# A change to a kernel

A Trainium2 kernel in raw Bass. Each change is traced through the code before it is run; then its result is given, and at the end why.

## The inputs

From the reference program:

~~~python
D_MODEL = 1024
BATCH = 1
SEQ = 1024
DEPTH = 1
GRID_W = 64
CTX_LEN = 256
D_MIX = D_MODEL
HG_WIDTH = D_MIX // 2
HG_HEAD_DIM = 128
HG_HEADS = HG_WIDTH // HG_HEAD_DIM
HG_EXPAND = 128
HG_KDIM = HG_HEADS * HG_EXPAND
POOL_WIDTH = D_MIX - HG_WIDTH
POOL_WINDOWS = (2, 4, 8, 16)
POOL_GROUP = POOL_WIDTH // len(POOL_WINDOWS)
IN_COLS = 2 * HG_KDIM + HG_KDIM + 2 * HG_WIDTH + POOL_WIDTH
CHUNK = 64
N_EXPERTS = 32
TOP_K = 4
D_FF = D_MODEL
SWIGLU_LIMIT = 7.0
SWIGLU_ALPHA = 1.702
MOE_BLOCK = 128
EPS = 1e-6
kernel_name = "hybrid_hgrn2_pool_moe_dit_block"
_drawn_inputs = setup_inputs
def setup_inputs(seed: int = 0) -> dict:
    key = jax.random.key(seed)
    ks = jax.random.split(key, 26)
    L, D, E, F = DEPTH, D_MODEL, N_EXPERTS, D_FF
    nrm = lambda k, s, sc: jax.random.normal(k, s, jnp.float32) * sc
    return {
        "x": nrm(ks[0], (BATCH, SEQ, D), 1.0),
        "c": nrm(ks[1], (BATCH, D), 1.0),
        "ctx": nrm(ks[2], (BATCH, CTX_LEN, D), 1.0),
        "c_ctx": nrm(ks[3], (D,), 1.0),
        "w_ada": nrm(ks[4], (L, D, 6 * D), 0.5 / math.sqrt(D)),
        "b_ada": nrm(ks[5], (L, 6 * D), 0.02),
        "g_pre_mix": 1.0 + nrm(ks[6], (L, D), 0.02),
        "g_post_mix": 1.0 + nrm(ks[7], (L, D), 0.02),
        "g_pre_ffn": 1.0 + nrm(ks[8], (L, D), 0.02),
        "g_post_ffn": 1.0 + nrm(ks[9], (L, D), 0.02),
        "w_in": nrm(ks[10], (L, D, IN_COLS), 1.0 / math.sqrt(D)),
        "w_out": nrm(ks[11], (L, D_MIX, D), 1.0 / math.sqrt(D_MIX)),
        "hgrn_lb_logits": nrm(ks[12], (L + 1, 2, HG_KDIM), 0.1),
        "hgrn_norm": 1.0 + nrm(ks[13], (L, HG_WIDTH), 0.02),
        "pool_w": nrm(ks[14], (L, len(POOL_WINDOWS), POOL_GROUP, POOL_GROUP), 1.0 / math.sqrt(POOL_GROUP)),
        "pool_scale": 1.0 + nrm(ks[15], (L, POOL_WIDTH), 0.1),
        "w_router": nrm(ks[16], (L, D, E), 1.0 / math.sqrt(D)),
        "b_router": nrm(ks[17], (L, E), 0.01),
        "w_gate": nrm(ks[18], (L, E, D, F), 1.0 / math.sqrt(D)),
        "b_gate": nrm(ks[19], (L, E, F), 0.01),
        "w_up": nrm(ks[20], (L, E, D, F), 1.0 / math.sqrt(D)),
        "b_up": nrm(ks[21], (L, E, F), 0.01),
        "w_down": nrm(ks[22], (L, E, F, D), 1.0 / math.sqrt(F)),
        "b_down": nrm(ks[23], (L, E, D), 0.01),
    }
def setup_inputs(seed=0):
    import zlib
    import numpy as np
    out = dict(_drawn_inputs(seed))
    spreads = {}
    factors = {'ctx': 6.955,
     'c_ctx': 8.0,
     'g_pre_mix': 3.838,
     'g_post_mix': 3.349,
     'g_post_ffn': 8.0,
     'hgrn_lb_logits': 8.0,
     'hgrn_norm': 5.713,
     'b_router': 3.001,
     'b_gate': 8.0,
     'b_up': 8.0,
     'b_down': 8.0}
    for name, (base, spread) in spreads.items():
        noise = np.random.default_rng([zlib.crc32(name.encode()), seed]).standard_normal(out[name].shape)
        drawn = base * np.exp(spread * noise) if base else spread * noise
        out[name] = __import__('jax').numpy.asarray(drawn.astype(out[name].dtype))
    for name, factor in factors.items():
        out[name] = (out[name] * factor).astype(out[name].dtype)
    return out
~~~

## The kernel

This version passes the check below. Parts that the changes do not touch are left out, as marked.

~~~python
import itertools
from contextlib import ExitStack
import concourse.bass as bass
from concourse import mybir
ALU = mybir.AluOpType
ACT = mybir.ActivationFunctionType
AX_X = mybir.AxisListType.X
F32 = mybir.dt.float32
BF16 = mybir.dt.bfloat16
U32 = mybir.dt.uint32
I32 = mybir.dt.int32
P = 128
# ... lines 13 to 16 left out
TOP_K = 4
# ... lines 18 to 21 left out
BLOCK = 128
GROUP = 32
GROUPS = BLOCK // GROUP
def hybrid_block_kernel(nc, x, c, ctx_tok, c_ctx, w_ada, b_ada, g_pre_mix, g_post_mix, g_pre_ffn,
                        g_post_ffn, w_in, w_out, lb_logits, hgrn_norm, pool_w, pool_scale, w_router,
                        b_router, w_gate, b_gate, w_up, b_up, w_down, b_down, out):
    SEQ, D = x.shape[1], x.shape[2]
    CTX = ctx_tok.shape[1]
    KT = D // P
# ... lines 31 to 34 left out
    NE = w_router.shape[2]
# ... lines 36 to 38 left out
    ITEMS = NE + TOP_K * SEQ // BLOCK - 1
    NTAB = ITEMS + 5
# ... lines 41 to 43 left out
    with ExitStack() as st:
# ... lines 45 to 60 left out
        slot_dram = nc.dram_tensor("slot_rows", [GROUP * NCOL, 2], I32).ap()
# ... lines 62 to 79 left out
        Kd = [r("k_fwd", TOK)[:], r("k_bwd", TOK)[:]]
        Fd = [r("f_fwd", TOK)[:], r("f_bwd", TOK)[:]]
        q_s, o_tok = r("q_sig", SEQ), r("o_tok", TL, P)
        r = region(108, 132)
        sig_f, sig_k = [None, None], [None, None]
        for d in range(2):
            sig_f[d], sig_k[d] = r(f"sig_f{d}", TOK), r(f"sig_nf{d}", TOK)
        q_raw = r("q_raw", SEQ)
        r = region(165, 191)
        states = [r("s_fwd", TL + 1, P), r("s_bwd", TL + 1, P)]
        k_mix = r("k_mix", SEQ)
        kT_sb = [k_mix[:, 0:512], k_mix[:, 512:1024]]
        att, v_tok, sig_g = r("att", TL, P), r("v_tok", NT, P), r("sig_g", TL, P)
        pw_sb = region(191, 193)("pw_sb", NG, P)
        wo_sb = region(0, 32)("w_out", KT, D)
        x1 = region(108, 140)("x1", TL, D)
        r = region(141, 165)
        hx2T = [r("hx2T0", KT, P), r("hx2T1", KT, P)]
        xn_t = [r("xn0", D), r("xn1", D)]
        gain = [None, r("gain_ffn", D)]
        gain[0] = r("gain_mix", D)
        bias_rows = region(185, 187)("bias_rows", 2, QUARTER)
        biasT = region(191, 193)("bias_t", 2 * KT, NE)
        wide_t = region(177, 181)("wide_t", D)
        b_dn = region(173, 177)("b_dn", D, parts=NE)
        wT = region(161, 165)("wT", TL, P, parts=NE)
        r = region(149, 157)
        y0_sb = [r(f"y0_{b}", HALF) for b in range(4)]
        r = region(181, 185)
        y0_sb += [r(f"y0_{b}", HALF) for b in range(4, 6)]
# ... lines 110 to 116 stand in the diff
        cnt, end_e, is_it = r("cnt", NE), r("end_e", NE), r("is_it", NE)
        by_e = r("by_e", 3, NE)
        of_it, tab_it, first_it = r("of_it", 3), r("tab_it", 3), r("first_it", 2)
        tab_diag = r("tab_diag", 3, NTAB)
        r = region(165, 173)
        of_j = r("of_j", TOP_K, NE)
        oh_j = r("oh_j", TL, TOP_K, NE)
        logit, w_full = r("logit", TL, NE), r("w_full", TL, NE)
        mask_bf, cum_bf = r("mask_bf", TL, NE, dt=BF16), r("cum_bf", TL, NE, dt=BF16)
        r = region(187, 189)
        top_v, top_f = r("top_v", TL, 8), r("top_f", TL, TOP_K)
        top_i, w_sum = r("top_i", TL, 8, dt=U32), r("w_sum", TL)
        w_route = r("w_route", TL, TOP_K)
        w_j = r("w_j", TOP_K, NE)
        r = region(189, 191)
        many, of_e = r("many", NE, TL), r("of_e", 3, NE)
        slot_at, slot_row = r("slot_at", TL, TOP_K, dt=U32), r("slot_row", TL, TOP_K, 2, dt=I32)
        mask_f, pos_f = r("mask_f", NE), r("pos_f", TOP_K)
        r = region(0, 64)
        w_gu = r("w_gu_e", 2, KT, D)
        w_dn = region(72, 104)("w_down_e", KT, D)
        y_all = region(0, 32)("y_all", TL, D)
        r = region(141, 149)
        xg, xr = r("xg", GROUPS, QUARTER), r("xr", GROUPS, KT, GROUP)
        r = region(149, 157)
        hT, yrow = r("hT", GROUPS, KT, GROUP), r("yrow", D)
        sig_t = region(161, 165)("sig_t", GROUPS, KT, GROUP)
        xT = region(177, 181)("xT", KT, BLOCK)
        guT = region(181, 189)("gu_t", GROUPS, 2, KT, GROUP)
        r = region(189, 191)
# ... lines 147 to 162 left out
        idx_g, idx_s = r("idx_g", GROUPS, dt=I32), r("idx_s", 1, dt=I32)
        base_row, row_q, base_f = r("base_row", GROUPS, dt=I32), r("row_q", GROUPS), r("base_f", GROUPS)
# ... lines 165 to 316 left out
        xn2_out, y_in = [sem(f"xn2_out{k}") for k in range(2)], [sem(f"y_in{t}") for t in range(TL)]
        logit_psum = sem("logit_psum")
        top_diff, top_exp, mask_ready, cum_ready, pos_psum = (
            sem(n) for n in ("top_diff", "top_exp", "mask_ready", "cum_ready", "pos_psum"))
        diag_tab, tab_psum, tables, logit_read = (sem(n) for n in ("diag_tab", "tab_psum", "tables", "logit_read"))
        gu_in, dn_in = [[sem(f"{m}_in{k}") for k in range(KT)] for m in ("gu", "dn")]
        slot_read, slots_found, slots_begun, slots_put, slots_in = (
            sem(n) for n in ("slot_read", "slots_found", "slots_begun", "slots_put", "slots_in"))
        row_tab_made, gidx_made, sidx_made = sem("row_tab_made"), sem("gidx_made"), sem("sidx_made")
        xg_in, xr_ready, xT_ready = sem("xg_in"), sem("xr_ready"), sem("xT_ready")
        gu_used, gate_ready, gu_evac, sig_ready = (sem(n) for n in ("gu_used", "gate_ready", "gu_evac", "sig_ready"))
        hT_ready, d_used, yr_ready = sem("hT_ready"), sem("d_used"), sem("yr_ready")
        w_full_ready, wT_psum, wT_ready, y0_psum, y0_ready = (
            sem(n) for n in ("w_full_ready", "wT_psum", "wT_ready", "y0_psum", "y0_ready"))
        b_dn_in, y0_out = sem("b_dn_in"), [sem(f"y0_out{b}") for b in range(len(y0_sb))]
        y_added = sem("y_added")
        fin_sq, fin_scaled, fin_dve, fin_pool, out_done = (
            sem(n) for n in ("fin_sq", "fin_scaled", "fin_dve", "fin_pool", "out_done"))
        Y_ZERO = 1
        W_GATE, W_UP, W_DOWN = (w[0].rearrange("e (k p) n -> e p k n", p=P) for w in (w_gate, w_up, w_down))
        def y0_buffer(n):
            return n % len(y0_sb), n // len(y0_sb)
        def rows_begun(eng, bs):
            for b in bs:
                eng.wait_ge(y0_out[b], 16 * sum(y0_buffer(n)[0] == b for n in range(2 * TL)))
        def last_item(eng):
            return eng.value_load(int_n[0:1, 0:1], min_val=NE - 1, max_val=ITEMS - 1)
        def item_before_last(eng):
            return eng.value_load(int_n[0:1, 1:2], min_val=NE - 2, max_val=ITEMS - 2)
        def item_expert(eng, m):
# ... lines 347 to 358 stand in the diff
            return w[bass.ds(e, 1), :, k, :].rearrange("o p n -> p (o n)")
        def apart(eng):
            eng.sem_inc(passed, 1)
        def cols(w):
            return w[0].rearrange("(k p) n -> p k n", p=P)
        def chunk_is_used(eng, n):
            eng.wait_ge(proj_psum, chunks[n][1])
        block = st.enter_context(nc.Block())
        @block.sync
        def _(sp):
            def ring_load(n):
                at = 0
                for w, col, width in chunks[n][0]:
                    sp.dma_start(ring[homes[n]][:, :, at:at + width],
                                 cols(w)[:, :, col:col + width]).then_inc(ring_in[homes[n]], 16)
                    at += width
            for k, (t0, nt, _) in enumerate(XPARTS):
                src = x[0] if t0 < TL else ctx_tok[0]
                lo = t0 % TL * P
                sp.dma_start(x_all[:, t0:t0 + nt, :], src[lo:lo + nt * P, :].rearrange("(t p) d -> p t d", p=P)
                             ).then_inc(x_in[k], 16)
            for n in range(KT):
                ring_load(n)
            for n in range(KT, KT + 2):
                ring_load(n)
            for n in range(KT):
                sp.dma_start(wr_sb[n % 4 * GROUP:(n % 4 + 1) * GROUP, n // 4:KT:2, :],
                             w_router[0, n * P:(n + 1) * P, :].rearrange("(q f) e -> f q e", f=GROUP)
                             ).then_inc(misc_in, 16)
            sp.dma_start(br_sb[:], b_router).then_inc(misc_in, 16)
            sp.wait_ge(consts, 3)
            sp.dma_start(pw_sb[:], pool_w[0].rearrange("g c d -> c g d")).then_inc(misc_in, 16)
            for n in range(KT + 2, len(chunks)):
                chunk_is_used(sp, chunk_before(n))
                ring_load(n)
            sp.wait_ge(proj_psum, last_hx)
            for k in range(KT):
                sp.dma_start(wo_sb[:, k, :], w_out[0, k * P:(k + 1) * P, :]).then_inc(wo_in, 16)
            sp.wait_ge(qk_ready, 16 * (HEADS - 1) + 2)
            sp.wait_ge(diag_psum, 2 * HEADS)
            sp.wait_ge(box_used, NG)
            sp.dma_start(x1[:], x[0].rearrange("(t p) d -> p t d", p=P)).then_inc(x1_in, 16)
            sp.wait_ge(o_psum, 2 * HEADS)
            for m, b in enumerate((b_gate, b_up)):
                rows = b[0].rearrange("e (b j f) -> j e b f", j=4, f=GROUP)
                for j in range(4):
                    sp.dma_start(bias_rows[j * NE:(j + 1) * NE, m, :].rearrange("e (b f) -> e b f", f=GROUP),
# ... lines 406 to 411 stand in the diff
                sp.dma_start(xn_dram[t * P:(t + 1) * P, :], xn_t[t % 2][:]).then_inc(xn2_out[t % 2], 16)
            sp.wait_ge(yx_psum, TL)
            sp.dma_start(b_dn[:], b_down[0]).then_inc(b_dn_in, 16)
            for k in range(KT):
                sp.dma_start(w_gu[:, 0, k, :], W_GATE[0, :, k, :]).then_inc(gu_in[k], 16)
                sp.dma_start(w_gu[:, 1, k, :], W_UP[0, :, k, :]).then_inc(gu_in[k], 16)
            sp.wait_ge(slots_put, 16 * TL * TOP_K)
            for j in range(4):
                sp.dma_start(slot_tab[j * GROUP:(j + 1) * GROUP].rearrange("i c v -> i (c v)"), slot_rows
                             ).then_inc(slots_in, 16)
            sp.wait_ge(tables, 1)
            n_last = last_item(sp)
            with sp.Fori(0, NE - 1) as e:
                last = last_item_of(sp, e)
                for k in range(KT):
                    sp.wait_ge(gu_used, last * KT + (k + 1))
                    sp.dma_start(w_gu[:, 0, k, :], rows_of(W_GATE, e + 1, k)).then_inc(gu_in[k], 16)
                    sp.dma_start(w_gu[:, 1, k, :], rows_of(W_UP, e + 1, k)).then_inc(gu_in[k], 16)
            sp.wait_ge(y_added, n_last * 16 + 16 * (Y_ZERO + 1))
            for t in range(TL):
                sp.dma_start(y_all[:, t, :], y_dram[t * P:(t + 1) * P, :]).then_inc(y_in[t], 16)
            for t in range(TL):
                if t in FIN_POOL:
                    sp.wait_ge(fin_pool, FIN_POOL.index(t) + 1)
                else:
                    sp.wait_ge(fin_dve, sum(u not in FIN_POOL for u in range(t + 1)))
                sp.dma_start(out[0, t * P:(t + 1) * P, :], x1[:, t, :]).then_inc(out_done, 16)
            sp.wait_ge(out_done, 16 * TL)
        @block.gpsimd
        def _(pool):
            count = [0]
            def link(ins):
                count[0] += 1
                ins.then_inc(pool_chain, 1)
                pool.wait_ge(pool_chain, count[0])
# ... lines 447 to 456 left out
            pool.sem_inc(consts, 1)
# ... lines 458 to 474 left out
            for n, tabl in ((GRID_W, cnt_c), (GRID_H, cnt_r)):
                link(G.iota(cnt_t[:, 0:n], pattern=[[1, n]], base=0, channel_multiplier=0,
                            allow_small_or_imprecise_dtypes=True))
                for g, w in enumerate(WINDOWS):
                    link(G.tensor_scalar(tabl[:, g, :], cnt_t[:, 0:n], float(w // 2), float(n), ALU.add, ALU.min))
                    link(G.tensor_scalar(cnt_l[:, 0:n], cnt_t[:, 0:n], float(-(w // 2)), 0.0, ALU.add, ALU.max))
# ... lines 481 to 489 left out
            for q in (3, 2, 1):
                link(G.affine_select(out=row_q[:], in_=row_q[:], compare_op=ALU.is_ge, fill=float(q - 1),
                                     base=-GROUP * q, pattern=[[0, GROUPS]], channel_multiplier=1))
            link(G.iota(spare[:], pattern=[[0, 1]], base=SEQ, channel_multiplier=1,
                        allow_small_or_imprecise_dtypes=True))
            link(G.iota(base_f[:], pattern=[[4 * GROUP, GROUPS]], base=4 * SEQ, channel_multiplier=4,
                        allow_small_or_imprecise_dtypes=True))
            link(G.tensor_scalar(row_q[:], row_q[:], float(1 - 4 * GROUP), None, ALU.mult))
            link(G.tensor_tensor(base_f[:], base_f[:], row_q[:], ALU.add))
            link(G.tensor_copy(base_row[:], base_f[:]))
            pool.sem_inc(consts, 1)
# ... lines 501 to 504 left out
            pool.dma_start(slot_rows, box[0][0:GROUP, 0:2 * NCOL].bitcast(I32)).then_inc(slots_begun, 16)
            pool.wait_ge(slots_begun, 32)
            def put_slots(t):
                pool.wait_ge(slots_found, t + 1)
                for j in range(TOP_K):
                    G.indirect_dma_start(slot_dram, bass.IndirectOffsetOnAxis(ap=slot_at[:, t, j:j + 1], axis=0),
                                         slot_row[:, t, j, :], None).then_inc(slots_put, 16)
            def spread_weights(t):
                link(G.tensor_tensor(w_j[:], oh_j[:, t], slot_row[:, t, :, 1:2].bitcast(F32).to_broadcast([P, TOP_K, NE]),
                                     ALU.mult))
                link(G.tensor_tensor(w_j[:, 0:2, :], w_j[:, 0:2, :], w_j[:, 2:4, :], ALU.add))
                G.tensor_tensor(w_full[:, t, :], w_j[:, 0, :], w_j[:, 1, :], ALU.add).then_inc(w_full_ready, 1)
                pool.wait_ge(w_full_ready, t + 1)
            for t in range(TL):
                put_slots(t)
                spread_weights(t)
            for k in range(2):
                pool.wait_ge(xn2_out[k], 16 * TL // 2)
            pool.wait_ge(slots_in, 16 * 4)
            pool.wait_ge(tables, 1)
            n_last = last_item(pool)
            def gather_begun(m):
                if not (isinstance(m, int) and m < 1):
                    pool.wait_ge(xr_ready, m)
                    apart(pool)
                col = item_column(pool, m)
                G.tensor_tensor(idx_g[:], slot_tab[:, bass.ds(col, GROUPS), 0:1].rearrange("p s o -> p (s o)"),
                                base_row[:], ALU.add).then_inc(gidx_made, 1)
                pool.wait_ge(gidx_made, m + 1)
                apart(pool)
            def gather(g):
                G.indirect_dma_start(xg[:, g, :], None, xn_quarters,
                                     bass.IndirectOffsetOnAxis(ap=idx_g[:, g:g + 1].bitcast(U32), axis=0)
                                     ).then_inc(xg_in, 16)
            def scatter(m):
                col = item_column(pool, m)
                pool.wait_ge(y_added, m * 16 + 16 * Y_ZERO)
# ... lines 542 to 548 stand in the diff
            for m in range(4):
                gather_begun(m)
                for g in range(GROUPS):
                    gather(g)
            pool.wait_ge(row_tab_made, 1)
            rows_begun(pool, range(len(y0_sb)))
            n_before = item_before_last(pool)
            with pool.Fori(0, n_before) as i:
                gather_begun(i + 4)
                for g in range(GROUPS):
                    gather(g)
                scatter(i)
            scatter(n_before)
            scatter(n_last)
            pool.wait_ge(xg_in, n_last * (16 * GROUPS) + 3 * 16 * GROUPS)
            for t in FIN_POOL:
                pool.wait_ge(fin_scaled, t + 1)
                G.tensor_tensor(x1[:, t, :], x1[:, t, :], y_all[:, t, :], ALU.add).then_inc(fin_pool, 1)
        @block.scalar
        def _(act):
            A = nc.scalar
            count = [0]
            def link(ins):
                count[0] += 1
                ins.then_inc(act_chain, 1)
                act.wait_ge(act_chain, count[0])
            def root(n, lo, hi):
                act.wait_ge(var_ready, n + 1)
                A.activation(rs_s[:, lo:hi], rs_v[:, lo:hi], ACT.Sqrt).then_inc(root_ready, 1)
            for row, n, src in ((V_BADA, 48, b_ada), (V_GPM, KT, g_pre_mix), (V_GQM, KT, g_post_mix),
# ... lines 579 to 760 left out
            weights_turned(4, 4)
            for t in range(4, TL):
                first_rows(t)
            def rows_scaled(m):
                act.wait_ge(xr_ready, m + 1)
                if not (isinstance(m, int) and m < 1):
                    act.wait_ge(gu_used, m * KT)
                    apart(act)
                for k in range(KT):
                    last = A.activation(xT[:, k, :].rearrange("p (g i) -> p g i", i=GROUP), xr[:, :, k, :],
                                        ACT.Identity, bias=fm[:, 1, k:k + 1], scale=fm[:, 0, k:k + 1])
                last.then_inc(xT_ready, 1)
            def sigmoid(m):
                act.wait_ge(gate_ready, m + 1)
                A.activation(sig_t[:].rearrange("p g b i -> p g (b i)"),
                             guT[:, :, 0].rearrange("p g b i -> p g (b i)"), ACT.Sigmoid, scale=SWIGLU_ALPHA
                             ).then_inc(sig_ready, 1)
            def weighted_rows(m):
                col = item_column(act, m)
                act.wait_ge(d_used, m * KT + KT)
                act.wait_ge(y_added, m * 16 + 16 * Y_ZERO)
                apart(act)
                for g in range(GROUPS):
                    for j in range(4):
                        js = slice(j * GROUP, (j + 1) * GROUP)
                        last = A.activation(yrow[g * GROUP:(g + 1) * GROUP, j * QUARTER:(j + 1) * QUARTER],
                                            ps[js, 4 + g // 2, g % 2 * QUARTER:(g % 2 + 1) * QUARTER], ACT.Copy,
                                            scale=slot_tab[js, bass.ds(col + g, 1), 1:2].bitcast(F32).rearrange(
                                                "p o s -> p (o s)"))
                last.then_inc(yr_ready, 1)
# ... lines 791 to 796 stand in the diff
            rows_begun(act, range(2, 4))
            with act.Fori(0, n_last) as i:
                e = item_expert(act, i + 1)
                rows_scaled(i + 2)
                sigmoid(i + 1)
                for k in range(KT):
                    act.wait_ge(d_used, i * KT + (k + 1))
# ... lines 804 to 809 stand in the diff
                    act.wait_ge(y_in[t], 16)
                    A.activation(wide_t[:], y_all[:, t, :], ACT.Square, accum_out=ssq[:, t:t + 1]).then_inc(fin_sq, 1)
                    act.wait_ge(fin_sq, t + 1)
                root(ROOT_YX + 2 * TL + g, lo, hi)
        @block.vector
        def _(dve):
            V = nc.vector
            count = [0]
            def link(ins):
                count[0] += 1
                ins.then_inc(dve_chain, 1)
                dve.wait_ge(dve_chain, count[0])
            n_root = [0]
            def rsqrt(n, lo, hi, width):
                n = n_root[0]
                n_root[0] += 1
                c_ = slice(lo, hi)
                V.tensor_scalar(rs_v[:, c_], ssq[:, c_], 1.0 / width, EPS, ALU.mult, ALU.add).then_inc(var_ready, 1)
                dve.wait_ge(root_ready, n + 1)
                link(V.reciprocal(rs_s[:, c_], rs_s[:, c_]))
                link(V.tensor_tensor(rs_t[:, c_], rs_s[:, c_], rs_s[:, c_], ALU.mult))
                link(V.tensor_tensor(rs_t[:, c_], rs_t[:, c_], rs_v[:, c_], ALU.mult))
                link(V.tensor_scalar(rs_t[:, c_], rs_t[:, c_], -0.5, 1.5, ALU.mult, ALU.add))
                link(V.tensor_tensor(rstd[:, c_], rs_s[:, c_], rs_t[:, c_], ALU.mult))
            dve.wait_ge(vec_psum, 1)
            V.tensor_copy(vecT[:], ps[:, 7, 0:120]).then_inc(vec_sb, 1)
            dve.wait_ge(vec_sb, 1)
            V.tensor_tensor(lbd[:], vecT[:, V_LB:V_LB + 2 * HEADS], vecT[:, V_LB + 2 * HEADS:V_LB + 4 * HEADS],
                            ALU.subtract).then_inc(lb_diff, 1)
            dve.wait_ge(cond_sig, 1)
# ... lines 840 to 898 left out
            def box_means(g):
# ... lines 900 to 941 left out
                dve.sem_inc(box_used, 1)
# ... lines 943 to 1073 left out
                dve.wait_ge(sq_done, len(XPARTS) + 2 + 2 * t)
                rsqrt(ROOT_YX + 1 + 2 * t, 0, 1, D)
                if t >= 2:
                    dve.wait_ge(xn2_out[t % 2], 16 * (t // 2))
                    dve.wait_ge(xt2_psum, t - 1)
                V.tensor_scalar(xn_t[t % 2][:].rearrange("p (q b f) -> p q b f", q=4, f=GROUP),
                                x1[:, t, :].rearrange("p (b q f) -> p q b f", q=4, f=GROUP), rstd[:, 0:1], None,
                                ALU.mult).then_inc(xn2_ready, 1)
                if t >= 2:
                    choose(t - 2)
                if t >= 3:
                    place(t - 3)
            choose(TL - 2)
            place(TL - 3)
            choose(TL - 1)
            place(TL - 2)
            place(TL - 1)
            link(V.tensor_copy(cnt[:], ps[:, 0, TL * NE:(TL + 1) * NE]))
            link(V.tensor_tensor(many[:], cnt[:].unsqueeze(2).to_broadcast([P, NE, TL]),
                                 slot_const[:, :, 1].unsqueeze(1).to_broadcast([P, NE, TL]), ALU.is_gt))
            link(V.tensor_reduce(out=by_e[:, 1, :], in_=many[:], axis=AX_X, op=ALU.add))
            link(V.tensor_scalar(by_e[:, 1, :], by_e[:, 1, :], 1.0, None, ALU.max))
            link(V.tensor_tensor_scan(end_e[:], ones[:, 0:NE], by_e[:, 1, :], 0.0, ALU.mult, ALU.add))
            link(V.tensor_tensor(by_e[:, 0, :], end_e[:], by_e[:, 1, :], ALU.subtract))
            link(V.scalar_tensor_tensor(out=is_it[:], in0=by_e[:, 1, :], scalar=float(-BLOCK), in1=cnt[:],
                                        op0=ALU.mult, op1=ALU.add))
            link(V.tensor_scalar(by_e[:, 2, :], is_it[:], float(-GROUP), None, ALU.is_le))
            for q in (2, 3):
                link(V.scalar_tensor_tensor(out=by_e[:, 2, :], in0=is_it[:], scalar=float(-q * GROUP),
                                            in1=by_e[:, 2, :], op0=ALU.is_le, op1=ALU.add))
# ... lines 1104 to 1109 stand in the diff
            link(V.tensor_tensor(of_e[:], by_e[:], is_it[:].unsqueeze(1).to_broadcast([P, 3, NE]), ALU.mult))
            link(V.tensor_reduce(out=of_it[:], in_=of_e[:], axis=AX_X, op=ALU.add))
            link(V.tensor_scalar(of_it[:, 0:1], of_it[:, 0:1], -1.0, item, ALU.mult, ALU.add))
            link(V.tensor_scalar(first_it[:, 0:1], of_it[:, 0:1], 0.0, None, ALU.is_equal))
            link(V.tensor_tensor(of_it[:, 1:3], of_it[:, 1:3], first_it[:, 0:1].to_broadcast([P, 2]), ALU.mult))
# ... lines 1115 to 1144 stand in the diff
                                ps[:, 2 * half:2 * half + 2, :].rearrange("p a n -> p (a n)")).then_inc(gu_evac, 1)
                dve.wait_ge(gu_evac, m * 2 + 2)
                both = guT[:].rearrange("p g w b i -> p g (w b) i")
                g, u = (guT[:, :, w].rearrange("p g b i -> p g (b i)") for w in range(2))
                lk(V.tensor_tensor(both, both, biasT[:, :, bass.ds(e, 1)].unsqueeze(1).to_broadcast(
                    [P, GROUPS, 2 * KT, GROUP]), ALU.add))
                V.tensor_scalar(g, g, SWIGLU_LIMIT, None, ALU.min).then_inc(gate_ready, 1)
                lk(V.tensor_scalar(u, u, SWIGLU_LIMIT, -SWIGLU_LIMIT, ALU.min, ALU.max))
                dve.wait_ge(gate_ready, m + 1)
                lk(V.scalar_tensor_tensor(out=u, in0=u, scalar=1.0, in1=g, op0=ALU.add, op1=ALU.mult))
                dve.wait_ge(sig_ready, m + 1)
                if not (isinstance(m, int) and m < 1):
                    dve.wait_ge(d_used, m * KT)
                    apart(dve)
                V.tensor_tensor(hT[:].rearrange("p g b i -> p g (b i)"), u,
                                sig_t[:].rearrange("p g b i -> p g (b i)"), ALU.mult).then_inc(hT_ready, 1)
            def rows_turned(m):
                dve.wait_ge(xg_in, m * (16 * GROUPS) + 16 * GROUPS)
                if not (isinstance(m, int) and m < 1):
                    dve.wait_ge(xT_ready, m)
                V.transpose(xr[:].rearrange("p g b i -> p (g b i)"), xg[:].rearrange("p g c -> p (g c)")
                            ).then_inc(xr_ready, 1)
            rows_turned(0)
            rows_turned(1)
            dve.wait_ge(slots_in, 16 * 4)
            for g in range(GROUPS):
                gs = slice(g * GROUP, (g + 1) * GROUP)
                last = V.tensor_scalar(row_tab[gs, :], slot_tab[gs, g:NCOL:GROUPS, 0], 0.25, spare[gs, 0:1], ALU.mult,
# ... lines 1173 to 1178 stand in the diff
            base = count[0]
            LOOP_LINKS = 3
            with dve.Fori(0, n_last) as i:
                at = [0]
                def lk(ins):
                    at[0] += 1
                    ins.then_inc(dve_chain, 1)
                    dve.wait_ge(dve_chain, i * LOOP_LINKS + (base + at[0]))
# ... lines 1187 to 1192 stand in the diff
                n_tail[0] += 1
                ins.then_inc(dve_chain, 1)
                dve.wait_ge(dve_chain, done + (base + n_tail[0]))
            for g, (lo, hi) in enumerate(FIN):
                dve.wait_ge(fin_sq, hi)
                c_ = slice(lo, hi)
                V.tensor_scalar(rs_v[:, c_], ssq[:, c_], 1.0 / D, EPS, ALU.mult, ALU.add).then_inc(var_ready, 1)
                dve.wait_ge(root_ready, ROOT_YX + 2 * TL + g + 1)
                lk(V.reciprocal(rs_s[:, c_], rs_s[:, c_]))
                lk(V.tensor_tensor(rs_t[:, c_], rs_s[:, c_], rs_s[:, c_], ALU.mult))
                lk(V.tensor_tensor(rs_t[:, c_], rs_t[:, c_], rs_v[:, c_], ALU.mult))
                lk(V.tensor_scalar(rs_t[:, c_], rs_t[:, c_], -0.5, 1.5, ALU.mult, ALU.add))
                lk(V.tensor_tensor(rstd[:, c_], rs_s[:, c_], rs_t[:, c_], ALU.mult))
                for t in range(lo, hi):
                    y = y_all[:, t, :]
                    V.scalar_tensor_tensor(out=y, in0=y, scalar=rstd[:, t:t + 1], in1=gain[1][:], op0=ALU.mult,
                                           op1=ALU.mult).then_inc(fin_scaled, 1)
                    if t not in FIN_POOL:
                        dve.wait_ge(fin_scaled, t + 1)
                        V.tensor_tensor(x1[:, t, :], x1[:, t, :], y, ALU.add).then_inc(fin_dve, 1)
        @block.tensor
        def _(pe):
            T = nc.tensor
            pe.wait_ge(consts, 1)
            pe.wait_ge(vec_in, 160)
            T.transpose(ps[:, 7, 0:120], vec_rows[:], ident[0:120, 0:120]).then_inc(vec_psum, 1)
            pe.wait_ge(cond_ready, 1)
            pe.wait_ge(consts, 2)
            ada_open = []
            def ada_columns():
# ... lines 1223 to 1305 left out
            def queries_of_level(at, w):
                return bass.AP(Q2, at, [[2 * SEQ, P], [2 * w, P // (2 * w)], [SEQ + w, 2], [1, w]])
# ... lines 1308 to 1419 left out
                    pe.wait_ge(proj_evac, window[HEADS])
                    yx(t, K_EARLY)
                    run(range(window[HEADS + 1], len(units)))
                    pe.wait_ge(proj_evac, len(units))
                    yx(t, K_LATE).then_inc(yx_psum, 1)
                elif t < TL:
                    if t >= 2:
                        pe.wait_ge(yx_used, t - 1)
                    yx(t, K_EARLY + K_LATE).then_inc(yx_psum, 1)
                if 1 <= t < TL:
                    turned_rows(t - 1)
                if 2 <= t < TL + 2:
                    logits(t - 2)
                if t >= 3:
                    places(t - 3)
                if t == TL:
                    turned_rows(t - 1)
            pe.wait_ge(cum_ready, TL)
            T.matmul(ps[:, 0, TL * NE:(TL + 1) * NE], ones_bf[:], cum_bf[:, TL - 1, :], start=True, stop=True
                     ).then_inc(pos_psum, 1)
            weights_turned(0, 4)
            for t in range(2):
                first_rows(t)
            pe.wait_ge(diag_tab, 1)
            T.matmul(ps[:, 0, TAB_AT:TAB_AT + 3 * NTAB], ones[:], tab_diag[:].rearrange("p a n -> p (a n)"),
                     start=True, stop=True).then_inc(tab_psum, 1)
            for t in range(2, 4):
                first_rows(t)
            weights_turned(4, 4)
            for t in range(4, TL):
# ... lines 1450 to 1467 stand in the diff
                    for g in groups:
                        for j in range(4):
                            last = T.matmul(
                                ps[j * GROUP:(j + 1) * GROUP, g, :].rearrange("p (w b f) -> p w b f", w=2, f=GROUP),
                                xT[:, k, g * GROUP:(g + 1) * GROUP],
                                w_gu[:, :, k, :].rearrange("p w (b q f) -> p w b q f", q=4, f=GROUP)[:, :, :, j, :],
# ... lines 1474 to 1496 stand in the diff
                                ps[j * GROUP:(j + 1) * GROUP, 4 + g // 2, g % 2 * QUARTER:(g % 2 + 1) * QUARTER],
                                hT[:, g, k, :], w_dn[:, k, j * QUARTER:(j + 1) * QUARTER],
                                start=k == 0 and g % 2 == 0, stop=k == KT - 1, skip_group_check=True)
# ... lines 1500 to 1517 stand in the diff
def kernel(**inputs):
    import numpy as _np
    import concourse.bacc as _bacc
    from concourse import mybir as _mybir
    from concourse.bass_utils import run_bass_kernel_spmd as _run
    nc = _bacc.Bacc("TRN2", target_bir_lowering=False, num_devices=1)
    arrays, args = {}, []
    for name in _INS:
        a = _np.ascontiguousarray(inputs[name])
        arrays[f"in_{name}_dram"] = a
        args.append(nc.dram_tensor(f"in_{name}_dram", a.shape, _mybir.dt.from_np(a.dtype), kind="ExternalInput").ap())
    shape = tuple(inputs["x"].shape)
    args.append(nc.dram_tensor("out_0_dram", shape, _mybir.dt.from_np(_np.dtype("float32")),
                               kind="ExternalOutput").ap())
    hybrid_block_kernel(nc, *args)
    r = _run(nc, [arrays], core_ids=[0])
    return r.results[0]["out_0_dram"]
~~~

## The check

Each version is built for the chip and then run in the instruction-level simulator with its race detector on. The run must end, and the outputs must be finite and agree with the reference within bounds. A version can fail by a data race, a semaphore race, a deadlock, NaN or inf, wrong values, a read of memory that it has not written, or a refusal by the build. The simulator fills memory that was never written with NaN and refuses most reads of bytes that still belong to an earlier tile.

## Change 1, to the kernel above

~~~diff
--- before.py
+++ after.py
@@ -110,7 +110,7 @@
         slot_tab = region(64, 72)("slot_tab", NCOL, 2, dt=I32)
         row_tab = region(169.5, 170.5)("row_tab", NCOL // GROUPS, dt=I32)
         r = region(104, 108)
-        int_e, int_v = r("int_e", NTAB, dt=I32), r("int_v", NTAB, dt=I32)
+        int_e = r("int_e", NTAB, dt=I32)
         int_c, int_q = r("int_c", NTAB, dt=I32), r("int_q", NTAB, dt=I32)
         int_last, int_n = r("int_last", NE, dt=I32), r("int_n", 8, dt=I32)
         tab_v, tab_c, tab_q = r("tab_v", NTAB), r("tab_c", NTAB), r("tab_q", NTAB)
@@ -347,12 +347,12 @@
             if isinstance(m, int) and m == 0:
                 return 0
             return eng.value_load(int_e[0:1, bass.ds(m, 1)], min_val=0, max_val=NE - 1)
-        def item_size(eng, m):
-            return eng.value_load(int_v[0:1, bass.ds(m, 1)], min_val=0, max_val=GROUPS - 1)
+        def rounds(eng):
+            return eng.value_load(int_n[0:1, 2:3], min_val=NE + 2, max_val=ITEMS + 2)
         def item_column(eng, m):
             return eng.value_load(int_c[0:1, bass.ds(m, 1)], min_val=0, max_val=NCOL - GROUPS)
         def item_pair(eng, m):
-            return eng.value_load(int_q[0:1, bass.ds(m, 1)], min_val=0, max_val=16 * NE + 15)
+            return eng.value_load(int_q[0:1, bass.ds(m, 1)], min_val=0, max_val=64 * NE + 63)
         def last_item_of(eng, e):
             return eng.value_load(int_last[0:1, bass.ds(e, 1)], min_val=0, max_val=ITEMS - 1)
         def rows_of(w, e, k):
@@ -406,6 +406,7 @@
                                  rows[j]).then_inc(brow_in, 16)
             sp.wait_ge(gated, 2 * HEADS)
             for k in range(KT):
+                sp.sem_inc(dn_in[k], 16)
                 sp.dma_start(w_dn[:, k, :], W_DOWN[0, :, k, :]).then_inc(dn_in[k], 16)
             for t in range(TL):
                 sp.wait_ge(xn2_ready, t + 1)
@@ -542,7 +543,7 @@
                 apart(pool)
                 G.tensor_copy(idx_s[:], row_tab[:, bass.ds(col >> 2, 1)]).then_inc(sidx_made, 1)
                 pool.wait_ge(sidx_made, m + 1)
-                pool.wait_ge(yr_ready, m + 1)
+                pool.wait_ge(yr_ready, m + 3)
                 apart(pool)
                 G.indirect_dma_start(y_dram, bass.IndirectOffsetOnAxis(ap=idx_s[:].bitcast(U32), axis=0), yrow[:],
                                      None, compute_op=ALU.add).then_inc(y_added, 16)
@@ -791,6 +792,7 @@
             act.wait_ge(tables, 1)
             act.wait_ge(slots_in, 16 * 4)
             n_last = last_item(act)
+            act.sem_inc(yr_ready, 2)
             rows_scaled(0)
             rows_scaled(1)
             sigmoid(0)
@@ -804,6 +806,7 @@
                     act.dma_start(w_dn[:, k, :], rows_of(W_DOWN, e, k)).then_inc(dn_in[k], 16)
                 weighted_rows(i)
             weighted_rows(n_last)
+            act.sem_inc(xT_ready, 1)
             A.activation(rs_s[:, 0:1], rs_v[:, 0:1], ACT.Sqrt)
             for g, (lo, hi) in enumerate(FIN):
                 for t in range(lo, hi):
@@ -1104,6 +1107,7 @@
             item = slot_const[:, 0, 0:1]
             link(V.tensor_scalar(is_it[:], end_e[:], item, None, ALU.is_le))
             link(V.tensor_reduce(out=tab_it[:, 0:1], in_=is_it[:], axis=AX_X, op=ALU.add))
+            V.tensor_scalar(first_it[:, 1:2], tab_it[:, 0:1], float(NE - 1), None, ALU.is_le)
             link(V.tensor_scalar(tab_it[:, 0:1], tab_it[:, 0:1], float(NE - 1), None, ALU.min))
             link(V.scalar_tensor_tensor(out=is_it[:], in0=by_e[:, 0, :], scalar=item, in1=is_it[:], op0=ALU.is_le,
                                         op1=ALU.subtract))
@@ -1115,30 +1119,33 @@
             link(V.scalar_tensor_tensor(out=of_it[:, 0:1], in0=of_it[:, 0:1], scalar=-1.0, in1=of_it[:, 1:2],
                                         op0=ALU.add, op1=ALU.add))
             link(V.tensor_scalar(tab_it[:, 1:2], of_it[:, 0:1], float(GROUPS), None, ALU.mult))
-            link(V.tensor_scalar(tab_it[:, 2:3], of_it[:, 2:3], -1.0, 3.0, ALU.mult, ALU.add))
+            link(V.tensor_scalar(tab_it[:, 2:3], of_it[:, 2:3], -1.0, float(GROUPS), ALU.mult, ALU.add))
+            link(V.tensor_tensor(tab_it[:, 2:3], tab_it[:, 2:3], first_it[:, 1:2], ALU.mult))
             V.tensor_tensor(tab_diag[:], ident[:, 0:NTAB].unsqueeze(1).to_broadcast([P, 3, NTAB]),
                             tab_it[:].unsqueeze(2).to_broadcast([P, 3, NTAB]), ALU.mult).then_inc(diag_tab, 1)
             link(V.tensor_scalar(end_e[:], end_e[:], -1.0, None, ALU.add))
             link(V.tensor_copy(int_last[:], end_e[:]))
             link(V.tensor_copy(int_n[:, 0:1], end_e[:, NE - 1:NE]))
-            link(V.tensor_scalar(int_n[:, 1:2], end_e[:, NE - 1:NE], -1.0, None, ALU.add))
+            V.tensor_scalar(int_n[:, 1:2], end_e[:, NE - 1:NE], -1.0, None, ALU.add)
+            link(V.tensor_scalar(int_n[:, 2:3], end_e[:, NE - 1:NE], 3.0, None, ALU.add))
             dve.wait_ge(tab_psum, 1)
             t_e, t_c, t_v = (ps[:, 0, TAB_AT + k * NTAB:TAB_AT + (k + 1) * NTAB] for k in range(3))
             V.tensor_copy(int_e[:], t_e)
-            V.tensor_copy(int_v[:], t_v)
             V.tensor_copy(tab_v[:], t_v)
             link(V.tensor_copy(tab_c[:], t_c))
-            V.scalar_tensor_tensor(out=tab_q[:], in0=t_e, scalar=float(GROUPS), in1=tab_v[:], op0=ALU.mult, op1=ALU.add)
+            V.scalar_tensor_tensor(out=tab_q[:], in0=t_e, scalar=64.0, in1=tab_v[:], op0=ALU.mult, op1=ALU.add)
             link(V.scalar_tensor_tensor(out=tab_c[:], in0=t_e, scalar=float(SEQ // GROUP), in1=tab_c[:], op0=ALU.mult,
                                         op1=ALU.add))
             V.tensor_scalar(int_c[:], tab_c[:], float(NCOL - GROUPS), None, ALU.min)
-            link(V.tensor_scalar(tab_q[:], tab_q[:], 4.0, 16.0, ALU.mult, ALU.add))
-            V.tensor_tensor(int_q[:, 0:NTAB - 2], tab_v[:, 0:NTAB - 2], tab_q[:, 2:NTAB], ALU.add).then_inc(tables, 1)
+            link(V.tensor_scalar(tab_q[:], tab_q[:], 64.0, None, ALU.add))
+            V.tensor_copy(int_q[:, 0:2], tab_q[:, 0:2])
+            V.scalar_tensor_tensor(out=int_q[:, 2:NTAB], in0=tab_v[:, 0:NTAB - 2], scalar=8.0, in1=tab_q[:, 2:NTAB],
+                                   op0=ALU.mult, op1=ALU.add).then_inc(tables, 1)
             dve.wait_ge(tables, 1)
             def swiglu(m, lk):
                 e = item_expert(dve, m)
                 if not (isinstance(m, int) and m < 1):
-                    dve.wait_ge(hT_ready, m)
+                    dve.wait_ge(hT_ready, m + 1)
                 dve.wait_ge(gu_used, m * KT + KT)
                 for half in range(2):
                     V.transpose(guT[:, 2 * half:2 * half + 2].rearrange("p g w b i -> p (g w b i)"),
@@ -1173,6 +1180,7 @@
                                        ALU.add)
             last.then_inc(row_tab_made, 1)
             rows_begun(dve, range(len(y0_sb)))
+            dve.sem_inc(hT_ready, 1)
             swiglu(0, link)
             rows_turned(2)
             n_last = last_item(dve)
@@ -1187,6 +1195,8 @@
                 swiglu(i + 1, lk)
                 rows_turned(i + 3)
                 assert at[0] == LOOP_LINKS
+            dve.wait_ge(d_used, n_last * KT + KT)
+            dve.sem_inc(gu_evac, 2)
             done = n_last * LOOP_LINKS
             n_tail = [0]
             def lk(ins):
@@ -1450,18 +1460,19 @@
                 first_rows(t)
             def gate_up(m, loaded, size):
                 pe.wait_ge(xT_ready, m + 1)
-                if not (isinstance(m, int) and m < 1):
-                    pe.wait_ge(gu_evac, m * 2)
+                pe.wait_ge(gu_evac, m * 2)
                 apart(pe)
-                with pe.If(size > 1):
-                    with pe.If(size == 3):
+                with pe.If(size > 2):
+                    with pe.If(size == 4):
                         gate_up_of(loaded, (2, 3), False)
                     with pe.Else():
                         gate_up_of(loaded, (2,), False)
-                with pe.If(size > 0):
+                with pe.If(size > 1):
                     gate_up_of(loaded, (0, 1), True)
                 with pe.Else():
-                    gate_up_of(loaded, (0,), True)
+                    with pe.If(size > 0):
+                        gate_up_of(loaded, (0,), True)
+                    apart(pe)
             def gate_up_of(loaded, groups, ends):
                 for k in range(KT):
                     pe.wait_ge(gu_in[k], loaded)
@@ -1474,23 +1485,24 @@
                                 start=k == 0, stop=k == KT - 1)
                     if ends:
                         last.then_inc(gu_used, 1)
-            def down(m, size):
-                pe.wait_ge(hT_ready, m + 1)
-                if not (isinstance(m, int) and m < 1):
-                    pe.wait_ge(yr_ready, m)
+            def down(n, size):
+                pe.wait_ge(hT_ready, n)
+                pe.wait_ge(yr_ready, n)
                 apart(pe)
+                with pe.If(size > 2):
+                    with pe.If(size == 4):
+                        down_of(n, (2, 3), False)
+                    with pe.Else():
+                        down_of(n, (2,), False)
                 with pe.If(size > 1):
-                    with pe.If(size == 3):
-                        down_of(m, (2, 3), False)
-                    with pe.Else():
-                        down_of(m, (2,), False)
-                with pe.If(size > 0):
-                    down_of(m, (0, 1), True)
+                    down_of(n, (0, 1), True)
                 with pe.Else():
-                    down_of(m, (0,), True)
-            def down_of(m, groups, ends):
+                    with pe.If(size > 0):
+                        down_of(n, (0,), True)
+                    apart(pe)
+            def down_of(n, groups, ends):
                 for k in range(KT):
-                    pe.wait_ge(dn_in[k], m * 16 + 16)
+                    pe.wait_ge(dn_in[k], n * 16)
                     for g in groups:
                         for j in range(4):
                             last = T.matmul(
@@ -1500,18 +1512,12 @@
                     if ends:
                         last.then_inc(d_used, 1)
             pe.wait_ge(tables, 1)
-            n_last, n_before = last_item(pe), item_before_last(pe)
-            size = item_size(pe, 0)
+            n_rounds = rounds(pe)
             pe.wait_ge(y0_ready, 2 * TL)
-            gate_up(0, 32, size)
-            e, size = item_expert(pe, 1), item_size(pe, 1)
-            gate_up(1, e * 32 + 32, size)
-            with pe.Fori(0, n_before) as i:
-                pair = item_pair(pe, i)
-                down(i, pair & 3)
-                gate_up(i + 2, (pair >> 4) * 32, (pair >> 2) & 3)
-            down(n_before, item_size(pe, n_before))
-            down(n_last, item_size(pe, n_last))
+            with pe.Fori(0, n_rounds) as n:
+                pair = item_pair(pe, n)
+                down(n, (pair >> 3) & 7)
+                gate_up(n, (pair >> 6) * 32, pair & 7)
 _INS = ["x", "c", "ctx", "c_ctx", "w_ada", "b_ada", "g_pre_mix", "g_post_mix", "g_pre_ffn", "g_post_ffn", "w_in",
         "w_out", "hgrn_lb_logits", "hgrn_norm", "pool_w", "pool_scale", "w_router", "b_router", "w_gate", "b_gate",
         "w_up", "b_up", "w_down", "b_down"]
~~~

### Trace

1. Hunks in order:
   - `int_v` is dropped from the 104–108 region.
   - `item_size` gives way to `rounds` (`int_n[0:1, 2:3]`), and the `int_q` bound grows.
   - SP adds 16 to each `dn_in[k]` before the first W_DOWN load.
   - Pool's scatter waits `yr_ready` at m+3.
   - ACT adds 2 to `yr_ready` early and 1 to `xT_ready` at the end.
   - DVE writes `first_it[:, 1:2]` without a link.
   - The size column becomes 4 minus a count, times that flag.
   - `int_n[:, 2:3]` is added, and `tab_q`/`int_q` are repacked.
   - `swiglu` waits `hT_ready` at m+1.
   - DVE adds 1 to `hT_ready` and, at the tail, 2 to `gu_evac`.
   - PE's gate_up/down take a size 0 to 4, `down` takes n, and one Fori replaces prologue, loop and epilogue.

2. Packing. `tab_q` = 64e + v. The next line on `tab_q`, `tensor_scalar(tab_q, tab_q, 64.0, None, ALU.add)`, is an add of 64, giving 64(e+1) + v. Columns 2 and up of `int_q` add 8·v[n-2]; columns 0 and 1 are copied. PE decodes `pair & 7` = v[n], `(pair >> 3) & 7` = v[n-2] and `(pair >> 6) * 32` = 32(e+1). For e=0 the load target is 32, the old constant. The maximum is 64·32 + 32 + 4 = 2084, below 64·32+63 = 2111. Values are exact in fp32.

3. Sizes. Old v 0/1/2/3 selected groups (0), (0,1), (2)+(0,1), (2,3)+(0,1). New size is v+1: 1 takes the inner If with (0,), 2 takes (0,1), 3 takes (2,) then (0,1), 4 takes (2,3) then (0,1). These match. An expert with count 0 has `is_it` = -128, count 3, size 1, so it still increments `gu_used` and `d_used` KT times.

4. Items past the end. The raw `tab_it[:, 0:1]` counts `end_e <= item`. At item n_last+1 all 32 ends qualify, so 32 <= 31 is false and the flag is 0; size 0. For item n_last, at most 31 ends qualify and the flag is 1. Highest round index is n_last+2 <= ITEMS+1, inside NTAB = ITEMS+5, and every `int_q` column is now written.

5. Round count. `end_e` already had 1 subtracted, so `int_n[:, 2:3]` = n_last+3, between NE+2 and ITEMS+2. The `int_n[:, 1:2]` write is unlinked, but it touches a separate column, and the linked op after it comes later on the strict FIFO.

6. Does the unlinked flag read get overtaken? `V.tensor_scalar(first_it[:, 1:2], tab_it[:, 0:1], ...)` is followed directly by the linked in-place min on `tab_it[:, 0:1]`. This is a write after read on one engine. The Trainium skill's PSUM page says the queue is strict FIFO, and its Vector engine page that the next op does not start until the pipe empties; the hazard the latter measures is a read after write, a late-visible result. Here the reader is first and both operands are the same [P,1], so the min cannot land before the earlier read. The flag itself is read only after many linked ops. A checker that demanded a wait for this pair is the residual risk, since `swiglu` and `spread_weights` do carry waits in similar positions.

7. `hT_ready`. DVE adds 1, then swiglu(0) makes 2, and swiglu(m) makes m+2. Round 2 (item 0) waits 2; round n waits n = (n-2)+2. Round 1 waits 1, met by the sem_inc, which sits after rows_turned(1). That needs xT_ready 1 from rows_scaled(0), not PE. swiglu(m) waits m+1, which is swiglu(m-1)'s increment. Round n_last+2 waits n_last+2, equal to the total.

8. `yr_ready`. ACT adds 2 before rows_scaled(0). Round 1 and round 2 pass on it; round 3 (item 1) waits 3, after weighted_rows(0). Scatter(0) waits 3, scatter(n_last) waits n_last+3, the total. Every increment comes from ACT in order, so no wait is met by the wrong one.

9. `dn_in`. SP's 16 plus the DMA's 16 gives 32, the round 2 wait. The sem_inc alone satisfies no executed wait, since rounds 0 and 1 have size 0. ACT's reload for item 1 comes after `d_used`, hence after the 32 was seen; it makes 48, the round 3 wait. The Trainium skill's DMA page says a DMA semaphore must be 0 at first DMA use, and here it may be 16. The wait values remain full multiples of 16 and the arithmetic is additive, so no data arrives unawaited; whether a tool enforces that rule is not settled by the code.

10. `xT_ready`. rows_scaled covers items 0, 1 and i+2 for i up to n_last-1, so n_last+2 increments. Round n_last+1 waits n_last+2. Round n_last+2 waits n_last+3, supplied by ACT after weighted_rows(n_last). Is this a cycle? PE executes down of item n_last before that wait, so `d_used` reaches (n_last+1)·KT first. weighted_rows(n_last) then needs only that and y_added from scatter(n_last-1), which needs yr_ready n_last+2. No cycle. The sem_inc also cannot overtake the last engine increment, because PE's round n_last+1 had consumed it before `d_used` advanced.

11. `gu_evac`. swiglu gives 2 per item, 2(n_last+1) in total. Round n_last+1 waits exactly that. Round n_last+2 waits two more, supplied by DVE after `d_used` n_last·KT+KT, produced by the same round's down. That closes without a cycle.

12. Order on PE for early rounds: gate_up 0, gate_up 1, down of item 0, gate_up 2, the old order. swiglu(1) waits d_used 8 before writing hT, from round 2's down, whose own wait is hT_ready 2 from swiglu(0). Middle round 10: down of item 8 waits hT_ready 10 (swiglu(8)), yr_ready 10 (weighted_rows(7)) and dn_in 160; gate_up(10) waits gu_evac 20, after swiglu(9). That is the former protection of banks 4–5 and 0–3.

13. Bank 0 tables: DVE's reads of t_e, t_c, t_v precede the `tables` increment that PE waits on before round 0. The `y0_ready` wait stays ahead of the loop. `gu_used` gets no increment in empty rounds; the largest printed wait, rows_scaled(n_last+1), needs (n_last+1)·KT, already given.

14. Control flow: the inner If in the new Else is followed by `apart(pe)`, so two branch joins do not coincide there. `passed` has no printed waiter. Removal of `int_v` leaves no printed reader, and the region only shrinks.

15. Weighing: every count meets its producer on the first, middle and last rounds, and the empty rounds touch no banks. The riskiest new access is the `tab_it` read in step 6, closed by FIFO order and the pipe drain; next is pre-incrementing `dn_in`, closed by the wait of 32. The forecast is that the version runs to its end with matching values.

Verdict before the run: it passes the check (chance of passing: 77 in 100).

### Result

The version passed the check. It also gave the right result on a Trainium2 chip.

## Why change 1 passed

A near version failed with a semaphore race:

~~~text
SemaphoreRace: Activation (I-2384) increments semaphore 210:xT_ready from 48 to 49 and is not ordered after PE (I-7031)'s wait for it >= 48, which can be met by Activation (I-2167) (incremented it to 48) and also by this update: on hardware the wait may pass after either.
~~~

From that version to this one:

~~~diff
--- before.py
+++ after.py
@@ -806,6 +806,6 @@
                     act.dma_start(w_dn[:, k, :], rows_of(W_DOWN, e, k)).then_inc(dn_in[k], 16)
                 weighted_rows(i)
+            weighted_rows(n_last)
             act.sem_inc(xT_ready, 1)
-            weighted_rows(n_last)
             A.activation(rs_s[:, 0:1], rs_v[:, 0:1], ACT.Sqrt)
             for g, (lo, hi) in enumerate(FIN):
@@ -1196,4 +1196,5 @@
                 rows_turned(i + 3)
                 assert at[0] == LOOP_LINKS
+            dve.wait_ge(d_used, n_last * KT + KT)
             dve.sem_inc(gu_evac, 2)
             done = n_last * LOOP_LINKS
~~~

The place closest to breaking is the extra `act.sem_inc(xT_ready, 1)` for the empty last round. `rows_scaled` gives n_last+2 increments, each attached to an engine instruction. PE's `gate_up` in round n_last+1 waits for that same n_last+2. The rule, from the skill's PSUM page, is that a sequencer instruction waits only for earlier instructions to be dispatched, so a bare increment can fire before the last scaling completes.

The near version put `sem_inc` before `weighted_rows(n_last)`. The message shows this: the increment from 48 to 49 is "not ordered after PE (I-7031)'s wait for it >= 48". Here 48 is n_last+2, so n_last was 46. By the message, on hardware the wait may pass after either; the `gate_up` behind it has size 0 and reads no `xT`.

In this version `weighted_rows(n_last)` comes first. Its `act.wait_ge(d_used, m * KT + KT)` is met only by round n_last+2's `down`, which PE issues after passing that wait. `dve.wait_ge(d_used, n_last * KT + KT)` does the same for `gu_evac`: PE's wait for 2(n_last+1) is behind it before DVE adds 2. The message names only `xT_ready`; `gu_evac` had no like race without that line, since `swiglu` already runs `dve.wait_ge(gu_evac, m * 2 + 2)`, which puts DVE's added 2 after the increments that PE's wait counts. The version passed in the simulator and gave the right result on the chip.

The trace in hindsight. Step 10 decided it: the `sem_inc` "cannot overtake the last engine increment", because PE's round n_last+1 wait is past before `d_used` advances. That is the near version's fault. Step 11 cites the matching `d_used` line for `gu_evac` but asks only about a cycle. Step 15 ranks the `tab_it` read and `dn_in` as riskiest and leaves `xT_ready` out.

Step 6 overstates its support. The skill's Vector engine page says that a next op that is not held starts before the pipe is empty, so the drain does not close the `tab_it` pair by itself. Its remark about waits "in similar positions" is right: `swiglu` waits for `hT_ready` before it overwrites `guT`, which the previous item's last multiply read, and the `w_full_ready` wait guards `w_j` in the same way. Step 14 guesses at the builder about branch joins.

The pass settles two doubts for the checker, the unlinked `tab_it` pair and `dn_in` starting at 16; the chip gave the right result with both.

To carry over. Where a bare `sem_inc` follows increments of the same semaphore that engine instructions make, check that the issuing engine has first waited for the last engine-made increment or for that of a later engine instruction of the same engine, has drained if it made them itself, or has waited on something the consumer produces after passing its wait for the last engine-made value.
